# A change to a kernel

A Trainium2 kernel in raw Bass. Each change is traced through the code before it is run; then its result is given, and at the end why.

## The inputs

From the reference program:

~~~python
D_MODEL = 1024
BATCH = 1
SEQ = 512
DEPTH = 2
DEC_BATCH = 8
DEC_SEQ = 8
PAST_LEN = 2048
PAGE_SIZE = 128
N_A = DEPTH // 2
N_B = DEPTH - N_A
MEM_W = D_MODEL // 4
H_MEM = 4
MEM_HD = MEM_W // H_MEM
N_MEM = 256
RET_HD = 128
H_RET = (D_MODEL - MEM_W) // RET_HD
RET_W = H_RET * RET_HD
RET_CHUNK = 128
V_HD = 128
H_MLA = (D_MODEL - MEM_W) // V_HD
MLA_W = H_MLA * V_HD
Q_LORA = 384
KV_LORA = 256
NOPE = 128
ROPE = 64
Q_BLOCK = 128
D_FF = 4 * D_MODEL
ROPE_BASE = 10000.0
EPS = 1e-6
kernel_name = 'yoco_retention_mla_memory_decoder_step'
F32 = jnp.float32
~~~

The reference program's inputs, by name, type and shape:

~~~text
x_prompt: float32 [1, 512, 1024]
x_sample: float32 [8, 8, 1024]
mem_prompt: float32 [1, 256, 1024]
state_ret: float32 [1, 8, 6, 128, 128]
cache_mla: float32 [160, 128, 320]
cache_mem_k: float32 [2, 8, 256, 4, 64]
cache_mem_v: float32 [2, 8, 256, 4, 64]
page_table: int32 [8, 16]
a_norm1: float32 [1, 1024]
a_w_in: float32 [1, 1024, 3328]
a_w_out: float32 [1, 1024, 1024]
b_norm1: float32 [1, 1024]
b_w_in: float32 [1, 1024, 640]
b_q_norm: float32 [1, 384]
b_w_qb: float32 [1, 384, 1152]
b_w_out: float32 [1, 1024, 1024]
kv_norm: float32 [1024]
w_dkv: float32 [1024, 320]
kv_a_norm: float32 [256]
w_uk: float32 [6, 256, 128]
w_uv: float32 [6, 256, 128]
mem_norm: float32 [2, 1024]
w_mem_k: float32 [2, 1024, 256]
w_mem_v: float32 [2, 1024, 256]
mlp_norm: float32 [2, 1024]
w_up: float32 [2, 1024, 4096]
w_down: float32 [2, 4096, 1024]
final_norm: float32 [1024]
~~~

## The kernel

This version passes the check below. Parts that the changes do not touch are left out, as marked.

~~~python
from contextlib import ExitStack
import numpy as np
import concourse.bass as bass
from concourse import mybir
F32 = mybir.dt.float32
F32R = mybir.dt.float32r
I32 = mybir.dt.int32
ALU = mybir.AluOpType
ACT = mybir.ActivationFunctionType
AX = mybir.AxisListType.X
P = 128
D = 1024
KD = D // P
SEQ, NB, TS = 512, 8, 8
NS = NB * TS
ROWS = SEQ + NS
HALF = ROWS // 2
RT = SEQ // P
DEPTH = 2
H_MEM, MEM_HD, NMEM, MEM_W = 4, 64, 256, 256
H_RET, RET_W = 6, 768
H_MLA, Q_LORA, KV, NOPE, ROPE = 6, 384, 256, 128, 64
# ... lines 23 to 28 left out
MEM_SCALE = float(MEM_HD) ** -0.5
# ... lines 30 to 32 left out
MEM_UNITS = 2 * RT
UNITS = MEM_UNITS + RT * H_MLA
CHUNKS = 16
PAIRS = NB // 2
# ... lines 37 to 43 stand in the diff
CHUNK = 512
M_MEM = 0
M_Z = M_MEM + 4 * DEPTH
# ... lines 47 to 62 left out
TILE = ROWS * 4
# ... lines 64 to 67 left out
A_MH = A_XL + ACTS
A_ML = A_MH + ACTS
# ... lines 70 to 72 left out
A_KT = A_WL + NSPLIT * KD * P * 4
A_MROW = A_KT + DEPTH * 2 * NMEM * 4
A_IDENT = A_MROW + DEPTH * 2 * 512 * 4
# ... lines 76 to 78 left out
A_RSTD = A_VEC + 256
A_SS = A_RSTD + TILE
# ... lines 81 to 100 left out
def build(nc, t, o):
    with ExitStack() as ctx:
        def sb(name, shape, dtype, where):
            size = int(np.prod(shape[1:])) * 4
            assert where >= BASE and where % 32 == 0 and where + size <= SB_END, (name, where, size)
            return nc.alloc_sbuf_tensor_at(name, shape, dtype, offset=where)
# ... lines 107 to 111 left out
        mh = sb("mh", [P, KD, ROWS], F32R, A_MH)
        ml = sb("ml", [P, KD, ROWS], F32R, A_ML)
# ... lines 114 to 118 left out
        ident = sb("ident", [P, P], F32, A_IDENT)
# ... lines 120 to 127 left out
        def area(start):
            where = [start]
            def take(name, shape, dtype=F32):
                w = where[0]
                where[0] += (int(np.prod(shape[1:])) * 4 + 31) // 32 * 32
                return sb(name, shape, dtype, w)
            take.where = where
            return take
# ... lines 136 to 149 left out
        z0 = takeA.where[0]
# ... lines 151 to 174 left out
        b0 = takeB.where[0]
        kn = takeB("kn", [P, H_MLA, SEQ])
        vrowB = takeB("vrowB", [P, RT, H_MLA * P])
        qs0 = takeB.where[0]
        qs = takeB("qs", [P, 6, NB, HT])
# ... lines 180 to 186 stand in the diff
            m = {}
# ... lines 188 to 197 stand in the diff
            m["qblk"] = tk(f"memqblk{layer}", [P, 2, NB, H_MEM * TS])
            mem.append(m)
        qn = sb("qn", [P, H_MLA, ROWS], F32, A_MH)
        ukT = sb("ukT", [P, H_MLA, KV], F32, A_ML)
        uk = sb("uk", [P, 2, H_MLA, NOPE], F32, A_ML + H_MLA * KV * 4)
        qa = sb("qa", [P, 3, ROWS], F32, A_XH + 3 * TILE)
# ... lines 204 to 219 left out
        vec = sb("vec", [P, 64], F32, A_VEC)
        ps = ctx.enter_context(nc.psum_tensor("ps", [P, 8, 512], F32))
# ... lines 222 to 228 left out
        dve_own, act_own = sem("dve_own"), sem("act_own")
# ... lines 230 to 234 left out
        ss_ps, std_ready = sem("ss_ps"), sem("std_ready")
        mem_hi, mem_lo = sem("mem_hi"), sem("mem_lo")
        kv_rows_ps, kv_rows = sem("kv_rows_ps"), sem("kv_rows")
        out_dma, y_out = sem("out_dma"), sem("y_out")
        gate_tanh = sem("gate_tanh")
        me_sc, me_max, me_exp, me_norm = sem("me_sc"), sem("me_max"), sem("me_exp"), sem("me_norm")
        me_tr, me_pt, me_pv, me_hi, me_lo = sem("me_tr"), sem("me_pt"), sem("me_pv"), sem("me_hi"), sem("me_lo")
        ms_kc = [sem(f"ms_kc{n}") for n in range(4)]
        ms_vc = [sem(f"ms_vc{n}") for n in range(4)]
        ms_q, ms_tr, ms_kT = sem("ms_q"), sem("ms_tr"), sem("ms_kT")
        ms_sc, ms_max, ms_exp, ms_ptr, ms_pt, ms_pv, ms_o, ms_otr, ms_hi, ms_lo = (
# ... lines 246 to 248 left out
        r_rows, r_act, r_dve, r_kv, r_os, r_state, r_o, r_osb = (
            sem(f"r_{n}") for n in ("rows", "act", "dve", "kv", "os", "state", "o", "osb"))
        r_cent, r_sq, r_var, r_std, r_mix, r_hi, r_lo = (
            sem(f"r_{n}") for n in ("cent", "sq", "var", "std", "mix", "hi", "lo"))
        r_diag, r_inv = sem("r_diag"), sem("r_inv")
        b_in, uk_in, uk_tr, uk_T = sem("b_in"), sem("uk_in"), sem("uk_tr"), sem("uk_T")
        c_done = sem("c_done")
        c_tr, c_row = sem("c_tr"), sem("c_row")
        qa_hi, qa_lo, qr_ready = sem("qa_hi"), sem("qa_lo"), sem("qr_ready")
# ... lines 258 to 261 left out
        pg_in = [[sem(f"pg_in{n}_{bb}") for bb in range(2)] for n in range(5)]
        uv_in, uvs_in, table_in = sem("uv_in"), sem("uvs_in"), sem("table_in")
        l_tr, l_keys_act, l_keys_dve, l_new, l_probs, l_back, l_sc, l_max, l_exp, l_alpha, l_pv, l_o, l_fin = (
            sem(f"l_{n}") for n in ("tr", "keys_act", "keys_dve", "new", "probs", "back", "sc", "max", "exp", "alpha", "pv", "o", "fin"))
# ... lines 266 to 296 left out
        def _(sp):
            def load(m, src, i=None, k=KD):
                if m >= NRAW or i is not None:
                    sp.wait_ge(wlo_ready, at(m - NRAW + 1, i))
                sp.dma_start(raw[:, m % NRAW, 0:k, :], src).then_inc(w_loaded[m % NRAW], 16)
            sp.dma_start(ident[:, :], t["c_ident"]).then_inc(mem_in, 16)
# ... lines 303 to 357 left out
            for n in range(1, CHUNKS):
# ... lines 359 to 361 left out
                elif SLOT[n] == 4:
                    sp.wait_ge(out_dma, 16 * (2 * DEPTH + 2))
# ... lines 364 to 367 left out
            for n in range(RT + 1):
                sp.wait_ge(y_row_dve, n + 1)
                dst = o["y_p"][0, P * n:P * n + P, :] if n < RT else o["y_s"].rearrange("b t d -> (b t) d")
                sp.dma_start(dst[:, 0:512], yrow[n][0:P if n < RT else NS, 0:512]).then_inc(y_out, 16)
# ... lines 372 to 382 left out
        def _(pool):
            def put(dst, src):
                pool.dma_start(dst, src).then_inc(out_dma, 16)
# ... lines 386 to 389 left out
            for dst, name in ((ropeC, "c_ropeC"), (ropeS, "c_ropeS"),
# ... lines 391 to 394 left out
                pool.dma_start(d, src).then_inc(consts_in, 16)
            def sample_memory(layer):
                m = mem[layer]
                def keys(b):
                    if b >= 4:
                        pool.wait_ge(ms_tr, NB * layer + b - 3)
                    pool.dma_start(m["kc"][:, b % 4], t["cache_mem_k"][layer, b].rearrange("(r p) h d -> p r (h d)", p=P)).then_inc(ms_kc[b % 4], 16)
                def values(b):
                    if b == 4:
                        pool.wait_ge(ms_pv, 2 * layer + 1)
                    pool.dma_start(m["vc"][:, b % 4], t["cache_mem_v"][layer, b].rearrange("(r p) h d -> p r (h d)", p=P)).then_inc(ms_vc[b % 4], 16)
# ... lines 406 to 415 left out
            pool.wait_ge(kv_rows, 8)
# ... lines 417 to 420 left out
            for h in range(H_RET):
                if h == 0:
                    pool.wait_ge(ms_lo, 2)
# ... lines 424 to 426 left out
                pool.wait_ge(r_state, h + 1)
# ... lines 428 to 430 left out
            pool.wait_ge(r_lo, H_RET)
# ... lines 432 to 438 left out
            pool.wait_ge(out_dma, 16 * n_out[0])
# ... lines 440 to 443 left out
        def _(pe):
# ... lines 445 to 492 left out
            mm(ps[:, 4, 0:NMEM], ones[:, :], ss[:, 0:NMEM], start=True, stop=True).then_inc(ss_ps, 1)
# ... lines 494 to 498 left out
            def kv_to_rows(m):
                if m >= 2:
                    pe.wait_ge(kv_rows, m - 1)
                src = kT[:, m // 4, m % 2, :] if m % 4 < 2 else vT[:, 2 * (m // 4) + m % 2, :]
# ... lines 503 to 510 left out
            def mem_step(layer, k):
                mb, u0 = mem[layer], MEM_UNITS * layer
# ... lines 513 to 524 left out
                if 0 <= u < MEM_UNITS:
                    pe.wait_ge(me_norm, u0 + u + 1)
# ... lines 527 to 534 left out
                if 0 <= u < MEM_UNITS:
                    i, a = u // 2, u % 2
                    pe.wait_ge(me_pt, u0 + u + 1)
                    if a == 0 and i:
                        pe.wait_ge(me_lo, RT * layer + i)
                    for b in range(2):
                        h = a + 2 * b
                        for r in range(2):
                            last = mm(ps[64 * a:64 * a + 64, 3, P * b:P * b + P],
# ... lines 544 to 623 stand in the diff
                pe.wait_ge(*((r_mix, h) if h else (ms_lo, 2)))
                for n in range(RT):
                    pe.transpose(ps[:, 4, P * n:P * n + P], zk[:, P * n:P * n + P], ident[:, :])
                for n in range(RT):
                    pe.transpose(ps[:, 5, P * n:P * n + P], zv[:, P * n:P * n + P], ident[:, :])
                pe.transpose(ps[0:NS, 6, 0:P], zk[:, SEQ:ROWS], ident[:, :])
# ... lines 630 to 634 left out
            def ret_kv(h):
                pe.wait_ge(r_act, h + 1)
                pe.wait_ge(r_dve, h + 1)
# ... lines 638 to 646 left out
            def ret_out(h):
                pe.wait_ge(r_os, h + 1)
                pe.wait_ge(r_state, h + 1)
# ... lines 650 to 654 left out
            def ret_cent(h):
                pe.wait_ge(r_osb, h + 1)
# ... lines 657 to 659 left out
            def ret_sums(h):
                pe.wait_ge(r_sq, h + 1)
# ... lines 662 to 665 left out
            def ret_norm(h):
                pe.wait_ge(r_diag, h + 1)
                for c in range(2):
                    last = mm(ps[:, (4, 7)[c], P:P + HALF], ones[:, :], sq[:, HALF * c:HALF * c + HALF], start=True, stop=True)
                last.then_inc(r_inv, 1)
            def z_tile(h, part, middle=None):
                for ks in (range(KD // 2), range(KD // 2, KD)):
# ... lines 673 to 681 stand in the diff
                        mem_step(0, 1)
                    end(h - 1)
            last_head = {2: ret_rows, 4: ret_kv, 6: ret_out, 7: ret_cent, 9: ret_sums, 11: ret_norm}
# ... lines 685 to 688 left out
            def out_and_mlp(layer):
                if layer == 0:
                    pe.wait_ge(me_lo, RT)
                    pe.wait_ge(ms_lo, 2)
# ... lines 693 to 727 left out
            for j in range(5):
                dense(M_BIN + j, tiles(mh), tiles(ml), ready=(mem_lo, lambda kk: 16 + kk + 1) if j == 0 else None)
            pe.wait_ge(std_ready, 5)
            stats(37)
# ... lines 732 to 738 stand in the diff
                    pe.wait_ge(ms_lo, 4)
                if n >= 2:
                    pe.wait_ge(*((c_row, n - 1) if n - 2 <= RT else (uk_T, n - 1 - (RT + 1))))
                bank = 4 + n % 2
                if n <= RT:
                    rows = P if n < RT else NS
                    for c in range(2):
                        pe.transpose(ps[0:rows, bank, P * c:P * c + P], cT[:, c, P * n:P * n + rows], ident[:, :])
                    pe.transpose(ps[0:rows, bank, 2 * P:2 * P + 64], krz[0:64, 0, P * n:P * n + rows], ident[0:64, 0:64]).then_inc(c_tr, 1)
                elif n < TURNS:
                    if n == RT + 1:
                        pe.wait_ge(uk_in, 32)
                    for c in range(2):
                        last = pe.transpose(ps[:, bank, P * c:P * c + P], uk[:, c, n - RT - 1, :], ident[:, :])
                    last.then_inc(uk_tr, 1)
# ... lines 754 to 779 left out
            def unit_scores(q):
# ... lines 781 to 789 left out
                else:
                    i, h = (q - MEM_UNITS) // H_MLA, (q - MEM_UNITS) % H_MLA
                    keys = P * (i + 1)
# ... lines 793 to 927 left out
            pe.wait_ge(ms_lo, 4)
# ... lines 929 to 958 left out
        def _(act):
            own = Count(act_own)
            def do(ins, count=own):
                ins.then_inc(count.sem, 1)
# ... lines 963 to 969 stand in the diff
                act.wait_ge(w_loaded[m % NRAW], at(loaded_value[m], i, 16 * LAP // NRAW))
                if m >= 2 or i is not None:
                    act.wait_ge(acc_ready, at(m - 1, i))
                k = k_tiles(m)
                do(f(wh[:, m % 2, 0:k, :], raw[:, m % NRAW, 0:k, :], ACT.Copy), C[whi_ready])
            def squares(src, n=ROWS):
# ... lines 976 to 1010 left out
            def mem_step(layer, k):
                mb, u0 = mem[layer], 2 * RT * layer
                if k < 2 * RT:
                    act.wait_ge(me_max, u0 + k + 1)
# ... lines 1015 to 1017 left out
                    for b in range(2):
                        do(f(mb["E"][:, k % 2, b, :], ps[:, k % 2, 256 * b:256 * b + 256], ACT.Exp,
                             bias=vec[:, v + 4 + b:v + 5 + b], scale=MEM_SCALE, accum_out=vec[:, v + 8 + b:v + 9 + b]),
                           C[me_exp] if b else own)
                u = k - 2
                if 0 <= u < 2 * RT:
                    act.wait_ge(me_tr, u0 + u + 1)
                    if u >= 2:
                        act.wait_ge(me_pv, u0 + u - 1)
                    do(f(mb["PT"][:, u % 2], ps[:, 2, :].rearrange("p (r c) -> p r c", r=2), ACT.Copy), C[me_pt])
                if k >= 4 and k % 2 == 0 and k < 2 * RT + 4:
# ... lines 1029 to 1066 stand in the diff
                do(f(vrow[:, :, :], ps[:, 5, :].rearrange("p (n d) -> p n d", n=RT), ACT.Copy), C[r_act])
            def ret_kv(h):
                act.wait_ge(r_kv, h + 1)
                do(f(osb[:, SEQ:ROWS], ps[:, 7, 0:NS], ACT.Copy), C[r_os])
            def ret_out(h):
                act.wait_ge(r_o, h + 1)
                do(f(osb[:, 0:SEQ], ps[:, 7, :], ACT.Copy), C[r_osb])
            def ret_cent(h):
                act.wait_ge(r_cent, h + 1)
                do(f(halves(ss[:, :]), ps[:, 5:7, 0:HALF], ACT.Square), C[r_sq])
            def ret_sums(h):
# ... lines 1078 to 1080 left out
            def ret_norm(h):
                act.wait_ge(r_mix, h + 1)
                do(f(mh[:, h, :], t1[:, :], ACT.Copy), C[r_hi])
            def z_tile(h, part, middle=None):
                m = M_Z + 2 + 4 * h + part
                w_head(m + 1)
                if middle:
                    middle(h - 1)
# ... lines 1089 to 1097 stand in the diff
                        mem_step(0, 1)
                    end(h - 1)
            last_head = {2: ret_rows, 4: ret_kv, 6: ret_out, 7: ret_cent, 9: ret_sums, 11: ret_norm}
# ... lines 1101 to 1151 left out
            for m in range(M_KV, M_QB):
                if m > M_KV:
                    w_head(m + 1)
                for kk in range(3 * (m - M_KV), min(3 * (m - M_KV) + 3, KD)):
                    head(mh[:, kk, :], res[:, kk, :], G_B1 + kk, C[mem_hi])
                act.wait_ge(acc_free, m + 1)
# ... lines 1158 to 1163 stand in the diff
                    squares(qa[:, j, :])
                    head(xh[:, j, :], qa[:, j, :], G_BQ + j, C[qa_hi])
            root(6, Q_LORA, rqn[:, :])
            def qb_tile(n):
                if M_QB + n + 1 < M_OUT[1]:
                    w_head(M_QB + n + 1)
                if n == 0:
                    for c in range(2):
                        act.dma_start(uk[:, c, :, :], t["w_uk"][:, P * c:P * c + P, :].rearrange("h p n -> p h n")).then_inc(uk_in, 16)
# ... lines 1173 to 1179 stand in the diff
                    do(f(kn[:, e, :], ps[:, e % 4, 0:SEQ], ACT.Copy), C[kv_act])
                else:
                    r, half = (e - H_MLA) // 2, (e - H_MLA) % 2
                    do(f(vrowB[:, r, 3 * P * half:3 * P * half + 3 * P], ps[:, e % 4, 0:3 * P], ACT.Copy), C[kv_act])
            def unit_exp(q):
# ... lines 1185 to 1190 left out
                if q < MEM_UNITS:
                    for b in range(2):
                        do(f(mE[:, q % 2, 256 * b:256 * b + 256], ps[:, q % 2, 256 * b:256 * b + 256], ACT.Exp,
                             bias=vec[:, v + 4 + b:v + 5 + b], scale=MEM_SCALE, accum_out=vec[:, v + 8 + b:v + 9 + b]),
                           C[u_exp] if b else own)
                else:
                    keys = P * ((q - MEM_UNITS) // H_MLA + 1)
                    do(f(mE[:, q % 2, 0:keys], ps[:, q % 2, 0:keys], ACT.Exp, bias=vec[:, v + 4:v + 5], scale=MLA_SCALE,
                         accum_out=vec[:, v + 8:v + 9]), C[u_exp])
            def unit_turn(q):
# ... lines 1201 to 1205 left out
                keys = CHUNK if q < MEM_UNITS else P * ((q - MEM_UNITS) // H_MLA + 1)
# ... lines 1207 to 1217 left out
            def keys(n, u):
                if not 0 <= n < CHUNKS:
                    return
                x = t_at["keys", n, u]
                act.wait_ge(l_tr, x + 1)
                if n >= 2:
                    act.wait_ge(l_sc, chunk_step(n - 2) + 1)
                do(f(cTs[n % 2][:, 4 * u:4 * u + 4, :], ps[:, 4 + x % 2, :].rearrange("p (g k) -> p g k", g=4), ACT.Copy), C[l_keys_act])
# ... lines 1226 to 1233 left out
            def sample_exp(s):
                act.wait_ge(l_max, s + 1)
                if s >= 2:
                    old = t_at["new", (s - 2) // 5, 0] if (s - 2) % 5 == 0 else t_at["probs", 4 * ((s - 2) // 5) + (s - 2) % 5 - 1, 0]
                    act.wait_ge(l_tr, old + 1)
                    act.wait_ge(l_o, s - 1)
                width = CHUNK if s % 5 else NEW
                do(f(sE[:, s % 2, 0:width], ps[:, 6, 0:width], ACT.Exp, bias=vec[:, 32 + s % 3:33 + s % 3], scale=MLA_SCALE,
                     accum_out=vec[:, 36 + s % 2:37 + s % 2]), C[l_exp])
                if s % 5:
                    do(f(vec[:, 38 + s % 2:39 + s % 2], vec[:, 32 + (s - 1) % 3:33 + (s - 1) % 3], ACT.Exp,
                         bias=vec[:, 32 + s % 3:33 + s % 3], scale=-1.0), C[l_alpha])
            act.wait_ge(out_dma, 16 * 2 * DEPTH)
# ... lines 1247 to 1269 left out
            for first, stop in ((0, 2), (2, RT + 1)):
# ... lines 1271 to 1276 left out
                for r in range(first, stop):
# ... lines 1278 to 1280 left out
                    dst = o["y_p"][0, P * r:P * r + P, 512:D] if r < RT else o["y_s"].rearrange("b t d -> (b t) d")[:, 512:D]
                    act.dma_start(dst, yrow[r][0:rows, 512:D]).then_inc(y_out_act, 16)
        @block.vector
        def _(dve):
            own = Count(dve_own)
            def do(ins, count=own):
                ins.then_inc(count.sem, 1)
# ... lines 1288 to 1294 stand in the diff
            def w_tail(m, i=None):
                dve.wait_ge(whi_ready, at(m + 1, i))
                k = k_tiles(m)
                do(tt(wl[:, m % 2, 0:k, :], raw[:, m % NRAW, 0:k, :], wh[:, m % 2, 0:k, :].bitcast(F32), ALU.subtract), C[wlo_ready])
            def tail(dst, src, g, hi, count):
                do(stt(dst, src, gain[:, g:g + 1], hi.bitcast(F32), ALU.mult, ALU.subtract), count)
# ... lines 1301 to 1308 left out
            def invert(nth, out):
                dve.wait_ge(std_ready, nth)
# ... lines 1311 to 1334 left out
            for m in range(M_MEM, M_Z):
# ... lines 1336 to 1340 left out
                dst = kT[:, m // 4, m % 2, :] if m % 4 < 2 else vT[:, 2 * (m // 4) + m % 2, :]
# ... lines 1342 to 1352 left out
            def mem_queries(layer):
                qb = mem[layer]["qblk"]
# ... lines 1355 to 1360 left out
            def mem_step(layer, k):
                mb, u0 = mem[layer], 2 * RT * layer
# ... lines 1363 to 1367 left out
                if k >= 5 and k % 2 and k < 2 * RT + 4:
                    i = (k - 5) // 2
                    dve.wait_ge(me_hi, RT * layer + i + 1)
                    do(tt(ml[:, 6:8, P * i:P * i + P], ps[:, 3, 0:2 * P].rearrange("p (b r) -> p b r", b=2),
                          mh[:, 6:8, P * i:P * i + P].bitcast(F32), ALU.subtract), C[me_lo])
                u = k - 1
                if 0 <= u < 2 * RT:
                    v = 16 * (u % 2)
                    dve.wait_ge(me_exp, u0 + u + 1)
# ... lines 1377 to 1431 stand in the diff
                do(tt(aT[:, :, :], ps[:, 7, :].rearrange("p (n i) -> p n i", n=RT),
                      maskA[:, h, :].unsqueeze(1).to_broadcast([P, RT, P]), ALU.mult))
                do(ts(krs[:, :], ps[0:NS, 6, 0:P], kdec[0:NS, H_RET + h:H_RET + h + 1], None, ALU.mult))
                do(copy(vrs[:, :], ps[0:NS, 6, P:2 * P]))
                do(tt(aTs[:, :], ps[0:NS, 6, 256:256 + NS], maskS[:, h, :], ALU.mult))
                do(tt(qd[:, 0:SEQ].rearrange("p (n i) -> p n i", n=RT), zq[:, 0:SEQ].rearrange("p (n i) -> p n i", n=RT),
# ... lines 1438 to 1442 left out
            def ret_kv(h):
# ... lines 1444 to 1453 left out
            def ret_out(h):
                pass
            def ret_cent(h):
                pass
            def ret_sums(h):
                dve.wait_ge(r_std, h + 1)
# ... lines 1460 to 1464 left out
            def ret_norm(h):
# ... lines 1466 to 1469 left out
                dve.wait_ge(r_hi, h + 1)
                do(tt(ml[:, h, :], t1[:, :], mh[:, h, :].bitcast(F32), ALU.subtract), C[r_lo])
            def z_tile(h, part, middle=None):
                m = M_Z + 2 + 4 * h + part
                w_tail(m + 1)
                if middle:
                    middle(h - 1)
                dst = z[:, h % 2, part, :]
                if part < 2:
                    dve.wait_ge(acc_ready, m + 1)
                    do(tt(halves(t1[:, :]), acc(m), halves(ropeC[:, :]), ALU.mult))
                    for a, b in ((0, 64), (64, 0)):
                        do(tt(halves(t2[a:a + 64, :]), acc(m)[b:b + 64], halves(ropeS[b:b + 64, :]), ALU.mult), C[acc_free] if a else own)
                    do(tt(dst, t1[:, :], t2[:, :], ALU.add))
                elif part == 2:
                    scaled(m, dst, rstd[:, :])
                else:
                    scaled(m, t1[:, :], rstd[:, :])
                    dve.wait_ge(gate_tanh, h + 1)
                    do(stt(dst, t2[:, :], 1.0, t1[:, :], ALU.add, ALU.mult))
# ... lines 1490 to 1498 stand in the diff
                        mem_step(0, 1)
                    end(h - 1)
            last_head = {2: ret_rows, 4: ret_kv, 6: ret_out, 7: ret_cent, 9: ret_sums, 11: ret_norm}
# ... lines 1502 to 1567 left out
            for m in range(M_KV, M_QB):
# ... lines 1569 to 1579 left out
                elif m < M_BIN + 3:
# ... lines 1581 to 1583 left out
                    dve.wait_ge(qa_hi, j + 1)
# ... lines 1585 to 1595 left out
            def qb_tile(n):
                m = M_QB + n
                if n == 0:
                    invert(6, rqn[:, :])
                if m + 1 < M_OUT[1]:
                    w_tail(m + 1)
                if n < H_MLA:
# ... lines 1603 to 1609 stand in the diff
                    dve.wait_ge(c_tr, k + 1)
                    do(copy(crow[0:rows, k, :], ps[0:rows, 4 + k % 2, 0:CKR]), C[c_row])
                elif k < TURNS:
                    dve.wait_ge(uk_tr, k - RT)
                    do(copy(ukT[:, k - RT - 1, :], ps[:, 4 + k % 2, 0:KV]), C[uk_T])
# ... lines 1615 to 1627 left out
            def latent_queries(half, which, c, count=own):
                rows, src = (slice(0, P), slice(0, P)) if half is None else (slice(64 * half[0], 64 * half[0] + 64), slice(64 * half[1], 64 * half[1] + 64))
# ... lines 1630 to 1678 left out
            def keys(n, u):
                if not 0 <= n < CHUNKS:
                    return
                x = t_at["keys", n, u]
                dve.wait_ge(l_tr, x + 1)
                if n >= 2:
                    dve.wait_ge(l_sc, chunk_step(n - 2) + 1)
                do(copy(cTs[n % 2][:, 4 * u:4 * u + 4, :], ps[:, 4 + x % 2, :].rearrange("p (g k) -> p g k", g=4)), C[l_keys_dve])
# ... lines 1687 to 1694 left out
            def back(n):
                x = t_at["back", n, 0]
                dve.wait_ge(l_tr, x + 1)
                dve.wait_ge(u_pv, MEM_UNITS)
                for bb in range(2):
                    b = 2 * n + bb
                    do(copy(ols[:, :, :, TS * b:TS * b + TS],
                            ps[:, 4 + x % 2, 0:2 * P].rearrange("p (c x) -> p c x", c=2)[:, :, 64 * bb:64 * bb + H_MLA * TS].rearrange("p c (h t) -> p c h t", t=TS)),
                       C[l_back] if bb else own)
            def sample_max(s):
                dve.wait_ge(l_sc, s + 1)
                width = CHUNK if s % 5 else NEW
                if s % 5 == 0:
                    do(tt(ps[:, 6, 0:NEW], ps[:, 6, 0:NEW], newmask[:, s // 5, :], ALU.add))
                do(dve.reduce_max(vec[:, 35:36], ps[:, 6, 0:width], AX))
                if s % 5:
                    do(ts(vec[:, 32 + s % 3:33 + s % 3], vec[:, 35:36], -MLA_SCALE, vec[:, 32 + (s - 1) % 3:33 + (s - 1) % 3], ALU.mult, ALU.min), C[l_max])
                else:
                    do(ts(vec[:, 32 + s % 3:33 + s % 3], vec[:, 35:36], -MLA_SCALE, None, ALU.mult), C[l_max])
            def sample_update(s):
# ... lines 1715 to 1724 left out
                if s % 5 == 4:
                    do(dve.reciprocal(vec[:, 41:42], vec[:, 40:41]))
                    if s >= 5:
                        dve.wait_ge(l_tr, t_at["back", s // 5 - 1, 0] + 1)
                    do(ts(sO[:, :], sA[:, :], vec[:, 41:42], None, ALU.mult), C[l_fin])
            dve.wait_ge(out_dma, 16 * 2 * DEPTH)
# ... lines 1731 to 1824 left out
~~~

## The check

Each version is built for the chip and then run in the instruction-level simulator with its race detector on. The run must end, and the outputs must be finite and agree with the reference within bounds. A version can fail by a data race, a semaphore race, a deadlock, NaN or inf, wrong values, a read of memory that it has not written, or a refusal by the build. The simulator fills memory that was never written with NaN and refuses most reads of bytes that still belong to an earlier tile. The race detector takes semaphore waits and drains, with what follows from them, as order. Queue order serves between TensorE's matmuls and transposes, except in the row-tile case below; on another engine it does not order a compute instruction's write after an earlier compute instruction's read, whatever the distance. It also counts as data races, when nothing orders them, two engines on one PSUM bank and 32-partition quadrant, reads included; two matmuls from different row tiles of one tiling mode into one bank and quadrant; and two Pool instructions in which different Q7 cores both read or both write the same 16 partitions, the cores being counted from each operand's start partition. A wait on an engine's compute instruction covers its earlier compute instructions. Most reads of SBUF or PSUM bytes last written under another tensor's name are refused, padding included.

## Change 1, to the kernel above

~~~diff
--- before.py
+++ after.py
@@ -37,7 +37,6 @@
 ITEMS = H_MLA + 2 * RT
 HT = H_MLA * TS
 SLOT = [0] + [(1, 2, 3, 0, 4)[(n - 1) % 5] for n in range(1, CHUNKS)]
-Z_SIDES = {3: 0, 5: 1, 7: 2, 8: 3}
 GROUP = 8
 NGROUP = D_FF // (GROUP * P)
 NEW = NS
@@ -180,7 +179,7 @@
         ropeCb = sb("ropeCb", [P, ROWS], F32, qs0 + 1024)
         ropeSb = sb("ropeSb", [P, ROWS], F32, qs0 + 1024 + TILE)
         rqn = sb("rqn", [P, ROWS], F32, qs0 + 1024 + 2 * TILE)
-        rcn = sb("rcn", [P, ROWS], F32, b0 + 2 * 8192)
+        rcn = sb("rcn", [P, ROWS], F32, A_MROW)
         mem = []
         for layer in range(DEPTH):
             tk = area((A_XH, b0)[layer])
@@ -188,10 +187,13 @@
             if layer == 0:
                 m = dict(E=tk(f"memE{layer}", [P, 2, 2, NMEM]),
                          PT=tk(f"memPT{layer}", [P, 2, 2, 2 * P]))
-                tk = area(z0 + 4 * TILE + 4 * NMEM * 4)
+                tk = area(z0 + 4 * TILE)
+                m["kcT"] = [tk(f"memkcT{layer}_{n}", [P, 2, NMEM]) for n in range(4)]
             m["kc"] = tk(f"memkc{layer}", [P, 4, 2, MEM_W])
             m["vc"] = tk(f"memvc{layer}", [P, 4, 2, MEM_W])
-            m["kcT"] = tk(f"memkcT{layer}", [P, 2, 2, NMEM])
+            if layer == 1:
+                m["kcT"] = [tk(f"memkcT{layer}_{n}", [P, 2, NMEM]) for n in range(2)]
+                m["kcT"] += [sb(f"memkcT{layer}_{n}", [P, 2, NMEM], F32, A_SS + 2048 * (n - 2)) for n in range(2, 4)]
             m["ES"] = tk(f"memES{layer}", [P, NMEM])
             m["PTS"] = tk(f"memPTS{layer}", [P, 2, P])
             m["OS"] = tk(f"memOS{layer}", [P, MEM_W])
@@ -544,80 +546,54 @@
                                       mrow[:, layer, r, MEM_W + 64 * h:MEM_W + 64 * h + 64],
                                       mb["PT"][:, u % 2, r, P * b:P * b + P], start=(r == 0), stop=(r == 1))
                     last.then_inc(me_pv, 1)
-            def mem_samples(layer, side):
-                mb, bank = mem[layer], 4
-                kc, vc, kcT, qb = mb["kc"], mb["vc"], mb["kcT"], mb["qblk"]
-                def keys(b):
-                    pe.wait_ge(ms_kc[b % 4], 16 * (2 * layer + b // 4 + 1))
-                    if b >= 2:
-                        pe.wait_ge(ms_kT, NB * layer + b - 1)
-                    elif layer == 0:
-                        pe.wait_ge(std_ready, 2)
-                        pe.wait_ge(kv_rows, 8)
-                    else:
-                        pe.wait_ge(std_ready, 6)
-                    for j in range(2):
-                        for r in range(2):
-                            last = pe.transpose(ps[:, bank + b % 2, 256 * j + P * r:256 * j + P * r + P],
-                                                kc[:, b % 4, r, P * j:P * j + P], ident[:, :])
-                    last.then_inc(ms_tr, 1)
-                def scores(b):
-                    bq, g = b % 4, b // 4
-                    pe.wait_ge(ms_kT, NB * layer + b + 1)
-                    if b == 0:
-                        pe.wait_ge(ms_q, layer + 1)
-                    elif bq == 0:
-                        pe.wait_ge(ms_exp, 2 * layer + g)
-                    for j in range(2):
-                        last = mm(ps[32 * bq:32 * bq + 32, bank + 2, 0:NMEM], qb[:, j, b, :], kcT[:, b % 2, j, :],
+            def sample_keys(layer, b):
+                kc = mem[layer]["kc"]
+                pe.wait_ge(ms_kc[b % 4], 16 * (2 * layer + b // 4 + 1))
+                if b >= 2:
+                    pe.wait_ge(ms_kT, NB * layer + b - 1)
+                elif layer == 0:
+                    pe.wait_ge(std_ready, 2)
+                    pe.wait_ge(kv_rows, 8)
+                else:
+                    pe.wait_ge(std_ready, 6)
+                for j in range(2):
+                    for r in range(2):
+                        last = pe.transpose(ps[:, 4 + b % 2, 256 * j + P * r:256 * j + P * r + P],
+                                            kc[:, b % 4, r, P * j:P * j + P], ident[:, :])
+                last.then_inc(ms_tr, 1)
+            def sample_scores(layer, g):
+                G, mb = 2 * layer + g, mem[layer]
+                pe.wait_ge(ms_kT, NB * layer + 4 * g + 4)
+                pe.wait_ge(*((ms_exp, G) if g else (ms_q, layer + 1)))
+                for j in range(2):
+                    for bq in range(4):
+                        last = mm(ps[32 * bq:32 * bq + 32, 6, 0:NMEM], mb["qblk"][:, j, 4 * g + bq, :], mb["kcT"][bq][:, j, :],
                                   start=(j == 0), stop=(j == 1))
-                    if bq == 3:
-                        last.then_inc(ms_sc, 1)
-                def turn(G):
-                    pe.wait_ge(ms_exp, G + 1)
-                    if G % 2:
-                        pe.wait_ge(ms_lo, G)
-                    for r in range(2):
-                        last = pe.transpose(ps[:, bank + 3, P * r:P * r + P], mb["ES"][:, P * r:P * r + P], ident[:, :])
-                    last.then_inc(ms_ptr, 1)
-                def values(G):
-                    pe.wait_ge(ms_pt, G + 1)
+                last.then_inc(ms_sc, 1)
+            def sample_turn(layer, g):
+                G, mb = 2 * layer + g, mem[layer]
+                pe.wait_ge(ms_exp, G + 1)
+                if g:
+                    pe.wait_ge(ms_lo, G)
+                for r in range(2):
+                    last = pe.transpose(ps[:, 7, P * r:P * r + P], mb["ES"][:, P * r:P * r + P], ident[:, :])
+                last.then_inc(ms_ptr, 1)
+            def sample_values(layer, g):
+                G, mb = 2 * layer + g, mem[layer]
+                pe.wait_ge(ms_pt, G + 1)
+                for bq in range(4):
+                    pe.wait_ge(ms_vc[bq], 16 * (G + 1))
+                for r in range(2):
                     for bq in range(4):
-                        pe.wait_ge(ms_vc[bq], 16 * (G + 1))
-                    for r in range(2):
-                        for bq in range(4):
-                            last = mm(ps[32 * bq:32 * bq + 32, bank + 3, 256:256 + MEM_W], mb["PTS"][:, r, 32 * bq:32 * bq + 32],
-                                      vc[:, bq, r, :], start=(r == 0), stop=(r == 1))
-                    last.then_inc(ms_pv, 1)
-                def back(G):
-                    pe.wait_ge(ms_o, G + 1)
-                    for j in range(2):
-                        last = pe.transpose(ps[:, bank + 3, P * j:P * j + P], mb["OS"][:, P * j:P * j + P], ident[:, :])
-                    last.then_inc(ms_otr, 1)
-                G = 2 * layer
-                keys(0)
-                for b in range(4):
-                    keys(b + 1)
-                    scores(b)
-                    side(b)
-                turn(G)
-                side(4)
-                for b in (4, 5):
-                    keys(b + 1)
-                    scores(b)
-                side(5)
-                values(G)
-                keys(7)
-                scores(6)
-                side(6)
-                back(G)
-                scores(7)
-                side(7)
-                turn(G + 1)
-                side(8)
-                values(G + 1)
-                side(9)
-                back(G + 1)
+                        last = mm(ps[32 * bq:32 * bq + 32, 7, 256:256 + MEM_W], mb["PTS"][:, r, 32 * bq:32 * bq + 32],
+                                  mb["vc"][:, bq, r, :], start=(r == 0), stop=(r == 1))
+                last.then_inc(ms_pv, 1)
+            def sample_back(layer, g):
+                G, mb = 2 * layer + g, mem[layer]
+                pe.wait_ge(ms_o, G + 1)
+                for j in range(2):
+                    last = pe.transpose(ps[:, 7, P * j:P * j + P], mb["OS"][:, P * j:P * j + P], ident[:, :])
+                last.then_inc(ms_otr, 1)
             def ret_rows(h):
                 zq, zk, zv = (z[:, h % 2, x, :] for x in range(3))
                 pe.wait_ge(acc_free, M_Z + 2 + 4 * h + 3)
@@ -673,9 +649,30 @@
                     dense(M_Z + 2 + 4 * h + part, tiles(xh), tiles(xl), part=ks)
                     if middle and 0 in ks:
                         middle(h - 1)
-            mem_samples(0, lambda n: z_tile(0, Z_SIDES[n]) if n in Z_SIDES else None)
+            def first_turn(h):
+                sample_turn(0, 1)
+            def first_back(h):
+                sample_back(0, 1)
+            sample_keys(0, 0)
+            sample_keys(0, 1)
+            z_tile(0, 0)
+            sample_keys(0, 2)
+            sample_keys(0, 3)
+            sample_scores(0, 0)
+            z_tile(0, 1)
+            sample_keys(0, 4)
+            sample_keys(0, 5)
+            sample_turn(0, 0)
+            sample_keys(0, 6)
+            sample_keys(0, 7)
+            sample_values(0, 0)
+            z_tile(0, 2)
+            sample_scores(0, 1)
+            sample_back(0, 0)
+            z_tile(0, 3, first_turn)
+            sample_values(0, 1)
             for h in range(1, H_RET):
-                for part, (middle, end) in enumerate(((None, ret_rows), (None, ret_kv), (ret_out, ret_cent), (ret_sums, ret_norm))):
+                for part, (middle, end) in enumerate(((first_back if h == 1 else None, ret_rows), (None, ret_kv), (ret_out, ret_cent), (ret_sums, ret_norm))):
                     z_tile(h, part, middle)
                     if (h, part) == (H_RET - 1, 3):
                         mem_step(0, 0)
@@ -732,7 +729,31 @@
             def qb_tile(n):
                 if n < M_OUT[1] - M_QB:
                     dense(M_QB + n, tiles(xh), tiles(xl), ready=(qa_lo, lambda kk: kk + 1) if n == 0 else None)
-            mem_samples(1, qb_tile)
+            sample_keys(1, 0)
+            sample_keys(1, 1)
+            qb_tile(0)
+            sample_keys(1, 2)
+            sample_keys(1, 3)
+            qb_tile(1)
+            sample_scores(1, 0)
+            qb_tile(2)
+            sample_keys(1, 4)
+            sample_keys(1, 5)
+            sample_turn(1, 0)
+            qb_tile(3)
+            sample_keys(1, 6)
+            sample_keys(1, 7)
+            sample_values(1, 0)
+            qb_tile(4)
+            sample_scores(1, 1)
+            sample_back(1, 0)
+            qb_tile(5)
+            qb_tile(6)
+            sample_turn(1, 1)
+            qb_tile(7)
+            sample_values(1, 1)
+            qb_tile(8)
+            sample_back(1, 1)
             def turn(n):
                 if n == 0:
                     pe.wait_ge(c_done, 1)
@@ -963,7 +984,7 @@
                 count.n += 1
                 act.wait_ge(count.sem, count.value())
             C = {s: Count(s) for s in (whi_ready, x_hi, sq_ready, h_hi, std_ready, mem_hi, kv_rows, gate_tanh, me_exp, me_pt,
-                                       me_hi, ms_exp, ms_pt, ms_hi, r_act, r_os, r_osb, r_sq, r_std, r_hi, qa_hi,
+                                       me_hi, ms_kT, ms_exp, ms_pt, ms_hi, r_act, r_os, r_osb, r_sq, r_std, r_hi, qa_hi,
                                        kv_act, u_exp, u_pt, u_hi, l_keys_act, l_new, l_exp, l_alpha, uv_hi, y_ready, y_rms, y_row_act, y_sq)}
             f = act.activation
             def w_head(m, i=None):
@@ -1029,38 +1050,26 @@
                     i = (k - 4) // 2
                     act.wait_ge(me_pv, u0 + 2 * i + 2)
                     do(f(mh[:, 6:8, P * i:P * i + P], ps[:, 3, 0:2 * P].rearrange("p (b r) -> p b r", b=2), ACT.Copy), C[me_hi])
-            def mem_samples(layer, side):
-                mb = mem[layer]
-                def exponentials(G):
-                    act.wait_ge(ms_max, G + 1)
-                    do(f(mb["ES"][:, :], ps[:, 6, 0:NMEM], ACT.Exp, bias=vec[:, 33:34], scale=MEM_SCALE,
-                         accum_out=vec[:, 34:35]), C[ms_exp])
-                def turned(G):
-                    act.wait_ge(ms_ptr, G + 1)
-                    do(f(mb["PTS"][:, :, :], ps[:, 7, 0:256].rearrange("p (r c) -> p r c", r=2), ACT.Copy), C[ms_pt])
-                def heads(G):
-                    g = G % 2
-                    act.wait_ge(ms_otr, G + 1)
-                    for a in range(2):
-                        for j in range(2):
-                            src = ps[64 * a:64 * a + 64, 7, P * j:P * j + P].rearrange("p (b h t) -> p b h t", b=4, h=H_MEM)[:, :, 2 * j + a, :]
-                            dst = mh[64 * a:64 * a + 64, 6 + j, SEQ + 32 * g:SEQ + 32 * g + 32].rearrange("p (b t) -> p b t", b=4)
-                            do(f(dst, src, ACT.Copy), C[ms_hi])
-                G = 2 * layer
-                for n in range(3):
-                    side(n)
-                exponentials(G)
-                side(3)
-                turned(G)
-                for n in range(4, 7):
-                    side(n)
-                heads(G)
-                exponentials(G + 1)
-                side(7)
-                turned(G + 1)
-                side(8)
-                side(9)
-                heads(G + 1)
+            def sample_keys(layer, b):
+                act.wait_ge(ms_tr, NB * layer + b + 1)
+                if b == 4:
+                    act.wait_ge(ms_sc, 2 * layer + 1)
+                do(f(mem[layer]["kcT"][b % 4][:, :, :], ps[:, 4 + b % 2, :].rearrange("p (j m) -> p j m", j=2), ACT.Copy), C[ms_kT])
+            def sample_exp(layer, g):
+                G, mb = 2 * layer + g, mem[layer]
+                act.wait_ge(ms_max, G + 1)
+                do(f(mb["ES"][:, :], ps[:, 6, 0:NMEM], ACT.Exp, bias=vec[:, 33:34], scale=MEM_SCALE,
+                     accum_out=vec[:, 34:35]), C[ms_exp])
+            def sample_turn(layer, g):
+                act.wait_ge(ms_ptr, 2 * layer + g + 1)
+                do(f(mem[layer]["PTS"][:, :, :], ps[:, 7, 0:256].rearrange("p (r c) -> p r c", r=2), ACT.Copy), C[ms_pt])
+            def sample_heads(layer, g):
+                act.wait_ge(ms_otr, 2 * layer + g + 1)
+                for a in range(2):
+                    for j in range(2):
+                        src = ps[64 * a:64 * a + 64, 7, P * j:P * j + P].rearrange("p (b h t) -> p b h t", b=4, h=H_MEM)[:, :, 2 * j + a, :]
+                        dst = mh[64 * a:64 * a + 64, 6 + j, SEQ + 32 * g:SEQ + 32 * g + 32].rearrange("p (b t) -> p b t", b=4)
+                        do(f(dst, src, ACT.Copy), C[ms_hi])
             def ret_rows(h):
                 act.wait_ge(r_rows, h + 1)
                 do(f(krow[:, :, :], ps[:, 4, :].rearrange("p (n d) -> p n d", n=RT), ACT.Copy, scale=kdec[:, h:h + 1]))
@@ -1089,9 +1098,28 @@
                 if part == 3:
                     act.wait_ge(acc_free, m + 1)
                     do(f(t2[:, :], t1[:, :], ACT.Tanh, scale=0.5), C[gate_tanh])
-            mem_samples(0, lambda n: z_tile(0, Z_SIDES[n]) if n in Z_SIDES else None)
+            def first_turn(h):
+                sample_turn(0, 1)
+            def first_back(h):
+                sample_heads(0, 1)
+            sample_keys(0, 0)
+            sample_keys(0, 1)
+            z_tile(0, 0)
+            sample_keys(0, 2)
+            sample_keys(0, 3)
+            z_tile(0, 1)
+            sample_exp(0, 0)
+            sample_keys(0, 4)
+            sample_keys(0, 5)
+            sample_turn(0, 0)
+            sample_keys(0, 6)
+            sample_keys(0, 7)
+            z_tile(0, 2)
+            sample_heads(0, 0)
+            sample_exp(0, 1)
+            z_tile(0, 3, first_turn)
             for h in range(1, H_RET):
-                for part, (middle, end) in enumerate(((None, ret_rows), (None, ret_kv), (ret_out, ret_cent), (ret_sums, ret_norm))):
+                for part, (middle, end) in enumerate(((first_back if h == 1 else None, ret_rows), (None, ret_kv), (ret_out, ret_cent), (ret_sums, ret_norm))):
                     z_tile(h, part, middle)
                     if (h, part) == (H_RET - 1, 3):
                         mem_step(0, 0)
@@ -1158,6 +1186,7 @@
                 if m < M_KV + 2:
                     squares(cT[:, m - M_KV, :])
                 if m == M_BIN:
+                    act.wait_ge(out_dma, 16 * 2 * DEPTH)
                     root(5, KV, rcn[:, :])
                 if M_BIN <= m < M_BIN + 3:
                     j = m - M_BIN
@@ -1173,7 +1202,29 @@
                     act.wait_ge(qa_lo, 3)
                     for c in range(2):
                         act.dma_start(uv[:, c, :, :], t["w_uv"][:, P * c:P * c + P, :].rearrange("h p n -> p h n")).then_inc(uv_in, 16)
-            mem_samples(1, qb_tile)
+            sample_keys(1, 0)
+            sample_keys(1, 1)
+            qb_tile(0)
+            sample_keys(1, 2)
+            sample_keys(1, 3)
+            qb_tile(1)
+            qb_tile(2)
+            sample_exp(1, 0)
+            sample_keys(1, 4)
+            sample_keys(1, 5)
+            sample_turn(1, 0)
+            qb_tile(3)
+            sample_keys(1, 6)
+            sample_keys(1, 7)
+            qb_tile(4)
+            qb_tile(5)
+            sample_heads(1, 0)
+            sample_exp(1, 1)
+            qb_tile(6)
+            qb_tile(7)
+            sample_turn(1, 1)
+            qb_tile(8)
+            sample_heads(1, 1)
             for e in range(0, ITEMS, 2):
                 act.wait_ge(kv_ps, e + 1)
                 if e < H_MLA:
@@ -1288,7 +1339,7 @@
                 count.n += 1
                 dve.wait_ge(count.sem, count.value())
             C = {s: Count(s) for s in (wlo_ready, acc_free, xT_taken, sq_used, mem_lo, x_lo, h_lo,
-                                       me_max, me_norm, me_lo, ms_q, ms_kT, ms_max, ms_o, ms_lo, r_dve, r_state, r_diag, r_mix, r_lo,
+                                       me_max, me_norm, me_lo, ms_q, ms_max, ms_o, ms_lo, r_dve, r_state, r_diag, r_mix, r_lo,
                                        c_done, c_row, qa_lo, qr_ready, uk_T, kv_dve, l_q, u_max, u_norm, u_lo,
                                        l_keys_dve, l_probs, l_back, l_max, l_o, l_fin, uv_lo, y_inv, y_row_dve, y_res, y_ss)}
             tt, stt, ts, copy = dve.tensor_tensor, dve.scalar_tensor_tensor, dve.tensor_scalar, dve.tensor_copy
@@ -1377,55 +1428,25 @@
                     do(dve.reciprocal(vec[:, v + 12:v + 14], vec[:, v + 8:v + 10]))
                     E = mb["E"][:, u % 2]
                     do(tt(E, E, vec[:, v + 12:v + 14].unsqueeze(2).to_broadcast([P, 2, NMEM]), ALU.mult), C[me_norm])
-            def mem_samples(layer, side):
-                mb, bank = mem[layer], 4
-                def keys(b):
-                    dve.wait_ge(ms_tr, NB * layer + b + 1)
-                    do(copy(mb["kcT"][:, b % 2], ps[:, bank + b % 2, :].rearrange("p (j m) -> p j m", j=2)), C[ms_kT])
-                def maximum(G):
-                    dve.wait_ge(ms_sc, G + 1)
-                    do(dve.reduce_max(vec[:, 32:33], ps[:, bank + 2, 0:NMEM], AX))
-                    do(ts(vec[:, 33:34], vec[:, 32:33], -MEM_SCALE, None, ALU.mult), C[ms_max])
-                def invert_sum(G):
-                    dve.wait_ge(ms_exp, G + 1)
-                    do(dve.reciprocal(vec[:, 35:36], vec[:, 34:35]))
-                def normalised(G):
-                    dve.wait_ge(ms_pv, G + 1)
-                    do(ts(mb["OS"][:, :], ps[:, bank + 3, 256:256 + MEM_W], vec[:, 35:36], None, ALU.mult), C[ms_o])
-                def low(G):
-                    g = G % 2
-                    dve.wait_ge(ms_hi, 4 * (G + 1))
-                    for a in range(2):
-                        for j in range(2):
-                            src = ps[64 * a:64 * a + 64, bank + 3, P * j:P * j + P].rearrange("p (b h t) -> p b h t", b=4, h=H_MEM)[:, :, 2 * j + a, :]
-                            sl = (slice(64 * a, 64 * a + 64), 6 + j, slice(SEQ + 32 * g, SEQ + 32 * g + 32))
-                            do(tt(ml[sl].rearrange("p (b t) -> p b t", b=4), src,
-                                  mh[sl].bitcast(F32).rearrange("p (b t) -> p b t", b=4), ALU.subtract),
-                               C[ms_lo] if a and j else own)
-                G = 2 * layer
-                for b in range(4):
-                    keys(b)
-                    if b:
-                        side(b - 1)
-                keys(4)
-                maximum(G)
-                side(3)
-                keys(5)
-                invert_sum(G)
-                side(4)
-                keys(6)
-                side(5)
-                normalised(G)
-                keys(7)
-                side(6)
-                low(G)
-                maximum(G + 1)
-                side(7)
-                invert_sum(G + 1)
-                side(8)
-                normalised(G + 1)
-                side(9)
-                low(G + 1)
+            def sample_max(layer, g):
+                dve.wait_ge(ms_sc, 2 * layer + g + 1)
+                do(dve.reduce_max(vec[:, 32:33], ps[:, 6, 0:NMEM], AX))
+                do(ts(vec[:, 33:34], vec[:, 32:33], -MEM_SCALE, None, ALU.mult), C[ms_max])
+            def sample_sum(layer, g):
+                dve.wait_ge(ms_exp, 2 * layer + g + 1)
+                do(dve.reciprocal(vec[:, 35:36], vec[:, 34:35]))
+            def sample_norm(layer, g):
+                dve.wait_ge(ms_pv, 2 * layer + g + 1)
+                do(ts(mem[layer]["OS"][:, :], ps[:, 7, 256:256 + MEM_W], vec[:, 35:36], None, ALU.mult), C[ms_o])
+            def sample_low(layer, g):
+                dve.wait_ge(ms_hi, 4 * (2 * layer + g + 1))
+                for a in range(2):
+                    for j in range(2):
+                        src = ps[64 * a:64 * a + 64, 7, P * j:P * j + P].rearrange("p (b h t) -> p b h t", b=4, h=H_MEM)[:, :, 2 * j + a, :]
+                        sl = (slice(64 * a, 64 * a + 64), 6 + j, slice(SEQ + 32 * g, SEQ + 32 * g + 32))
+                        do(tt(ml[sl].rearrange("p (b t) -> p b t", b=4), src,
+                              mh[sl].bitcast(F32).rearrange("p (b t) -> p b t", b=4), ALU.subtract),
+                           C[ms_lo] if a and j else own)
             def ret_rows(h):
                 zq = z[:, h % 2, 0, :]
                 dve.wait_ge(r_rows, h + 1)
@@ -1490,9 +1511,21 @@
             do(dve.memset(sq[NS:P, SEQ:ROWS], 0.0))
             do(dve.memset(mem[0]["qblk"][:, :, :, :], 0.0))
             mem_queries(0)
-            mem_samples(0, lambda n: z_tile(0, Z_SIDES[n]) if n in Z_SIDES else None)
+            def first_back(h):
+                sample_low(0, 1)
+            z_tile(0, 0)
+            sample_max(0, 0)
+            sample_sum(0, 0)
+            z_tile(0, 1)
+            sample_norm(0, 0)
+            z_tile(0, 2)
+            sample_max(0, 1)
+            sample_low(0, 0)
+            sample_sum(0, 1)
+            z_tile(0, 3)
+            sample_norm(0, 1)
             for h in range(1, H_RET):
-                for part, (middle, end) in enumerate(((None, ret_rows), (None, ret_kv), (ret_out, ret_cent), (ret_sums, ret_norm))):
+                for part, (middle, end) in enumerate(((first_back if h == 1 else None, ret_rows), (None, ret_kv), (ret_out, ret_cent), (ret_sums, ret_norm))):
                     z_tile(h, part, middle)
                     if (h, part) == (H_RET - 1, 3):
                         mem_step(0, 0)
@@ -1603,7 +1636,23 @@
                     scaled(m, qn[:, n, :], rqn[:, :])
                 elif m < M_OUT[1]:
                     rotary(m, ((qr[:, n - H_MLA, :], 0, P),), rqn[:, :], C[qr_ready])
-            mem_samples(1, qb_tile)
+            qb_tile(0)
+            sample_max(1, 0)
+            qb_tile(1)
+            sample_sum(1, 0)
+            qb_tile(2)
+            qb_tile(3)
+            sample_norm(1, 0)
+            qb_tile(4)
+            sample_max(1, 1)
+            sample_low(1, 0)
+            sample_sum(1, 1)
+            qb_tile(5)
+            qb_tile(6)
+            qb_tile(7)
+            sample_norm(1, 1)
+            qb_tile(8)
+            sample_low(1, 1)
             for k in range(ITEMS):
                 if k <= RT:
                     rows = P if k < RT else NS
~~~

### Trace

1. Hunks in diff order.
- `Z_SIDES` goes.
- `rcn` moves from `b0 + 2 * 8192` to `A_MROW`.
- `kcT` becomes four 2048-byte tensors. Layer 0 starts at `z0 + 4 * TILE`. Layer 1 has two in the area and two at `A_SS` and `A_SS + 2048`.
- PE: `mem_samples` becomes `sample_keys/scores/turn/values/back` on banks 4 to 7, with a new order among `z_tile` and `qb_tile`.
- ACT: `ms_kT` is counted there, `kcT` is copied there, and an `out_dma` wait of 64 precedes `root(5, ...)`.
- DVE: the key copies go; the max, sum, norm and low steps are reordered. `first_back` runs inside head 1's part 0.

2. Layer 0 layout. Before, `kc` began at `z0+4*TILE+4096`: kc 8192, vc 8192 and kcT 4096 end at +24576. Now kcT takes 4*2048 = 8192, kc 8192 and vc 8192, again +24576. So `ES`, `PTS`, `OS` and `qblk` keep their addresses. The first 4096 bytes, skipped before, now hold kcT[0] and kcT[1]. Does their earlier owner still get read? The owner is not printed; a `vT` of four NMEM rows would fit. PE's first `sample_keys` waits `kv_rows` 8, and ACT writes kcT only after `ms_tr` 1, so all row transposes precede the write. `vc` now also covers +20480 to +24576, which Pool loads early; what lived there before is in left-out lines.

3. Head 1 and the aliasing. If `z` starts at `z0`, its slot 1 is `z0+9216` to `z0+18432`, over kcT and the first 1024 bytes of kc. DVE writes it at `z_tile(1, 0)`, after `sample_max(0,1)` waited `ms_sc` 2. That covers PE's last read of kcT and of kc. `OS`, read by `sample_back(0,1)`, lies at +26624 from slot 1's start, beyond its 9216 bytes. Clear.

4. Layer 1 layout. kc is at b0, vc at +8192, kcT[0..1] at +16384 to +20480, `ES` at +20480 as before. qblk ends at 25600 = `qs0 + 1024`, where `ropeCb` starts, so there is no overlap. kcT[2..3] span `A_SS` to `A_SS+4096`. An `ss` of one TILE is 2304 bytes, so the last 1792 bytes belong to a neighbour whose address is left out. For `ss`, PE waits `std_ready` 6 before any layer 1 key, and ACT's write waits for `ms_tr` 11, so the sums were read. If the neighbour is scratch for `rotary`, DVE reaches qb tiles 6 to 8 only after `sample_max(1,1)` waited `ms_sc` 4, which follows PE's last kcT read. Nothing printed shows live data there.

5. `rcn` at `A_MROW`. It needs 2304 bytes; layer 0's half of mrow is 2*512*4 = 4096, so layer 1's rows stay whole. PE's last layer 0 read of mrow precedes `me_lo` RT, which the output stage waits on. Could an output DMA still read it? The added `act.wait_ge(out_dma, 16 * 2 * DEPTH)` is 64, the same value ACT and DVE wait for later. Pool's puts follow `kv_rows` 8, long before, so no cycle arises. DVE's invert follows `std_ready` 5. Closed, as far as the left-out put order allows.

6. `ms_kT` count. ACT's C gains it and DVE's loses it, so there is one incrementer. Layer 0 gives 1 to 8, layer 1 gives 9 to 16. PE key b waits 8*layer+b-1, so bank 4+b%2 is free of the ACT read two keys earlier. kcT[b%4] is reused at b=4: ACT waits `ms_sc` 2*layer+1, and b=5 to 7 follow it on ACT. Closed.

7. `sample_scores`: `for j` is outside `for bq`, so four groups are open at once in bank 6. Does one `start` clear another's bits? The outputs are 32-partition quadrants, and the Trainium skill's PSUM page puts a zero region at bank times written quadrants, so each clears only its own. `sample_values` has the same shape.

8. Layer 0 by hand. PE runs keys 0,1, z0, keys 2 (kT 1), 3 (kT 2), scores (kT 4). ACT runs keys 0,1, head z1, keys 2,3, head z2 (needs z0 done), then exp (ms_max 1). DVE runs z0, max (ms_sc 1), sum (ms_exp 1), z1. PE z1 needs DVE's tail from its z0 step: present. PE key 4 needs kT 3, key 5 kT 4, turn ms_exp 1, key 6 kT 5, key 7 kT 6; ACT gives 5 and 6 after exp, then PTS on ms_ptr 1. PE values needs ms_pt 1, which ACT does before keys 6,7. PE z2 has its tail from DVE z1. DVE norm (ms_pv 1) precedes DVE z2; PE back needs ms_o 1. ACT heads, then exp on ms_max 2; DVE max, low (ms_hi 4), sum (ms_exp 2). No cycle.

9. Could Pool's order stall it? PE now takes key 7 before the first values, and Pool's `values(4)` waits `ms_pv` 1. If key 7's load were issued after `values(4)`, PE would hang. That loop is left out; the old PE already took keys 5 and 6 before values, which keys 4 to 7 issued together satisfies. Nothing printed shows the bad order.

10. Head 0 tail. PE turn inside z3 waits ms_exp 2 and ms_lo 1; ACT's middle waits ms_ptr 2 before tanh; PE values waits ms_pt 2; DVE norm waits ms_pv 2 after z3. In z_tile(1,0) PE back waits ms_o 2, ACT heads ms_otr 2, DVE low ms_hi 8. `ret_rows(0)` then waits ms_lo 2 before touching banks 4 to 7. Bank 4 and 5 reads ended by kT 8, already awaited by PE.

11. Layer 1 by hand. ACT exp stands after `qb_tile(2)`, whose head for qb3 needs qb1 done; PE does qb1 before scores. DVE max needs ms_sc 3, then qb1 gives the qb2 tail for PE. PE keys 4 to 7 need kT 11 to 14. DVE norm (pv 3) precedes DVE qb4, whose tail qb5 PE needs only after back. ACT qb5 needs qb4 done. PE qb6 needs the tail from DVE qb5, after sum (ms_exp 4), after ACT exp, after ms_otr 3: PE issued that earlier. Turn ms_exp 4 and ms_lo 3, values ms_pt 4, back ms_o 4: each producer comes earlier. Nine tiles, 0 to 8, as before.

12. Small buffers. ES is rewritten after ms_ptr; PTS after the next ms_ptr; OS after the next ms_pv; vec 34 after ms_max, which follows DVE's reciprocal. Bank 7 has turn after ms_lo, values after ms_pt, back after ms_o, so no two engines meet there.

13. No printed line gives a failure. The riskiest new access is kcT[3] past the end of `ss`; for `ss` itself the `std_ready` 6 wait closes it, and the neighbour is unseen. Next comes Pool's load order. The forecast is a pass with that residue.

Verdict before the run: it passes the check (chance of passing: 74 in 100).

### Result

The version passed the check. It also gave the right result on a Trainium2 chip.

## Why change 1 passed

A near version failed with a data race:

~~~text
RaceCondition: Single-core race (core 0)
WRITE(memkcT1_0_122) without proper synchronization with prior op READ(rcn_107) which is DVE instruction #612, but this WRITE is only synchronized with DVE instructions through #610.
[cut]
~~~

From that version to this one:

~~~diff
--- before.py
+++ after.py
@@ -180,5 +180,5 @@
         ropeSb = sb("ropeSb", [P, ROWS], F32, qs0 + 1024 + TILE)
         rqn = sb("rqn", [P, ROWS], F32, qs0 + 1024 + 2 * TILE)
-        rcn = sb("rcn", [P, ROWS], F32, b0 + 2 * 8192)
+        rcn = sb("rcn", [P, ROWS], F32, A_MROW)
         mem = []
         for layer in range(DEPTH):
@@ -1187,4 +1187,5 @@
                     squares(cT[:, m - M_KV, :])
                 if m == M_BIN:
+                    act.wait_ge(out_dma, 16 * 2 * DEPTH)
                     root(5, KV, rcn[:, :])
                 if M_BIN <= m < M_BIN + 3:
~~~

Layer 1's `kc` and `vc` take 8192 bytes each from `b0`, so `memkcT1_0` starts at `b0 + 16384`. That is the old `rcn` address, `b0 + 2 * 8192`.

In the earlier kernel the overlap was safe: DVE made the key copy itself, and its `do` waits on its own count after each instruction. This change moves the copy to ACT's `sample_keys`, which before key 0 waits only on `ms_tr`. PE's first layer 1 keys wait `std_ready` 6, a count from ACT, which need not cover DVE's last use of `rcn`.

The near version, with `rcn` left there, shows this: the write of `memkcT1_0_122` was ordered with DVE only through #610, while #612 still read `rcn_107`. The rule is the checker's: an overwrite of what another engine's compute instruction reads needs a wait that covers the earlier read.

`rcn = sb(..., A_MROW)` separates the two. Its 2304 bytes fit in layer 0's 4096 bytes of mrow. The added `act.wait_ge(out_dma, 16 * 2 * DEPTH)`, 64, comes before `root(5, KV, rcn[:, :])` and likely holds that write behind output DMAs still reading those rows. The move without the wait: not run.

The trace in hindsight. The forecast was right. Step 5 decided most: it checked the 2304 bytes at `A_MROW` and tied the added wait of 64 to output DMAs. It never asked why `rcn` had to move. Step 4 placed kcT[0..1] at +16384 without comparing that with the old `rcn` address, and step 6 noted the copy's move to ACT without drawing the ordering consequence. Step 13 named kcT[3] beside `ss` as the riskiest access; the near run points to kcT[0]. Steps 2, 4, 5 and 9 rested on left-out lines: the old owner, the neighbour of `ss`, the put order and Pool's load order. The pass settles those doubts for the simulator, and the chip gave the right result too.

To carry over. When a copy moves from one engine to another, list every tensor that shares bytes with its destination, and check that each earlier reader, ordered before only by the old engine's own waits, is now covered by a wait on the new one.
